# A change to a kernel

A Trainium2 kernel in Tile. Each change is traced through the code before it is run; then its result is given, and at the end why.

## The inputs

From the reference program:

~~~python
D_MODEL = 1024
BATCH = 1
SEQ = 512
DEPTH = 2
N_META = 16
CHUNK = 64
SUB = 16
RET_HEADS = 4
RET_DK = 128
RET_DV = 128
GLA_HEADS = 4
GLA_DK = 64
GLA_DV = 128
GLA_GATE_RANK = 16
GLA_TAU = 16.0
D_FF = 2816
CONV_W = 3
ROPE_BASE = 10000.0
EPS = 1e-6
RET_QK = RET_HEADS * RET_DK
RET_V = RET_HEADS * RET_DV
GLA_QK = GLA_HEADS * GLA_DK
GLA_V = GLA_HEADS * GLA_DV
D_MIX = RET_V + GLA_V
IN_SPLITS = (RET_QK, RET_QK, RET_V, RET_V, GLA_QK, GLA_QK, GLA_V, GLA_V, GLA_GATE_RANK)
IN_WIDTH = 2 * RET_QK + 2 * RET_V + 2 * GLA_QK + 2 * GLA_V + GLA_GATE_RANK
kernel_name = "hybrid_retention_gla_convffn"
_drawn_inputs = setup_inputs
def setup_inputs(seed: int = 0) -> dict:
    key = jax.random.key(seed)
    ks = jax.random.split(key, 18)
    nrm = lambda k, shape, s: jax.random.normal(k, shape, jnp.float32) * s
    gain = lambda k, shape: 1.0 + 0.02 * jax.random.normal(k, shape, jnp.float32)
    return {
        "x": nrm(ks[0], (BATCH, SEQ, D_MODEL), 1.0),
        "meta_tokens": nrm(ks[1], (N_META, D_MODEL), 1.0),
        "pre_mix_norm": gain(ks[2], (DEPTH, D_MODEL)),
        "w_in": nrm(ks[3], (DEPTH, D_MODEL, IN_WIDTH), D_MODEL ** -0.5),
        "gla_gate_w2": nrm(ks[4], (DEPTH, GLA_GATE_RANK, GLA_QK), GLA_GATE_RANK ** -0.5),
        "gla_gate_b": nrm(ks[5], (DEPTH, GLA_QK), 0.1),
        "ret_norm_w": gain(ks[6], (DEPTH, RET_V)),
        "gla_norm_w": gain(ks[7], (DEPTH, GLA_V)),
        "w_out": nrm(ks[8], (DEPTH, D_MIX, D_MODEL), D_MIX ** -0.5),
        "post_mix_norm": gain(ks[9], (DEPTH, D_MODEL)),
        "pre_ffn_norm": gain(ks[10], (DEPTH, D_MODEL)),
        "ffn_up": nrm(ks[11], (DEPTH, D_MODEL, 2 * D_FF), D_MODEL ** -0.5),
        "ffn_conv_w": nrm(ks[12], (DEPTH, CONV_W, 2 * D_FF), CONV_W ** -0.5),
        "ffn_conv_b": nrm(ks[13], (DEPTH, 2 * D_FF), 0.02),
        "ffn_down": nrm(ks[14], (DEPTH, D_FF, D_MODEL), D_FF ** -0.5),
        "post_ffn_norm": gain(ks[15], (DEPTH, D_MODEL)),
    }
def setup_inputs(seed=0):
    import zlib
    import numpy as np
    out = dict(_drawn_inputs(seed))
    spreads = {}
    factors = {'ret_norm_w': 2.885, 'gla_norm_w': 3.08, 'post_ffn_norm': 2.822}
    for name, (base, spread) in spreads.items():
        noise = np.random.default_rng([zlib.crc32(name.encode()), seed]).standard_normal(out[name].shape)
        drawn = base * np.exp(spread * noise) if base else spread * noise
        out[name] = __import__('jax').numpy.asarray(drawn.astype(out[name].dtype))
    for name, factor in factors.items():
        out[name] = (out[name] * factor).astype(out[name].dtype)
    return out
~~~

## The kernel

This version passes the check below. Parts that the changes do not touch are left out, as marked.

~~~python
import math
from contextlib import ExitStack
import concourse.bass as bass
import concourse.tile as tile
from concourse import mybir
from concourse._compat import with_exitstack
F16 = mybir.dt.float16
F32 = mybir.dt.float32
U8 = mybir.dt.uint8
AF = mybir.ActivationFunctionType
ALU = mybir.AluOpType
P = 128
NMETA = 16
SEQ = 512
L = NMETA + SEQ
D = 1024
KD = D // P
DEPTH = 2
INW = 3600
DFF = 2816
KF = DFF // P
NH = 4
# ... lines 23 to 25 left out
CHUNKS = [(0, 128), (128, 128), (256, 128), (384, 128), (512, 16)]
HALF = 256
SPLIT = 232
WN = max(272, L - SPLIT)
LEVELS = [1, 2, 4, 8, 16, 32, 64]
SX = 8.0
SW = 128.0
SA = 8.0
IXW = 1.0 / (SX * SW)
IW = 1.0 / SW
TICK = 2
STAGES = (8, 5)
# ... lines 38 to 44 stand in the diff
IAW = 1.0 / (SA * SW)
C_RQ, C_RK, C_RV, C_RG, C_GQ, C_GK, C_GV, C_GR, C_GA = 0, 512, 1024, 1536, 2048, 2304, 2560, 3072, 3584
R_PRE, R_POST, R_PREF, R_POSTF, R_RET, R_GLA, R_GB = 0, 16, 32, 48, 64, 72, 80
NROW = 84
TILES = [("ga", 0)] + [(nm, h) for nm, n in (("gk", 2), ("gq", 2), ("gv", 4)) for h in range(n)]
TILES += [(nm, 2 * i + j) for i in range(2) for nm in ("rk", "rq", "rv") for j in range(2)]
TILES += [(nm, h) for nm in ("gr", "rg") for h in range(4)]
QAHEAD = 8
WFIRST = 6
HK = KF // 2
HT = SEQ // 2
# ... lines 56 to 61 stand in the diff
    t = pool.tile([shape[0], -(-n * size // CELL) * CELL // size], dt, tag=tag, name=name, **({"bufs": bufs} if bufs else {}))[:, :n]
    names = "abcdef"[: len(shape) - 1]
    return t if len(names) == 1 else t.rearrange(f"p ({' '.join(names)}) -> p {' '.join(names)}", **dict(zip(names, shape[1:])))
class Block:
    def __init__(self, kern, layer, src, nk, c0, w):
        self.kern, self.src, self.nk, self.c0, self.w = kern, src, nk, c0, w
        self.unit = self.st = None
# ... lines 69 to 75 stand in the diff
    def fetch(self):
        if self.unit is not None:
            return
        nc = self.kern.nc
        if self.st is None:
# ... lines 81 to 90 stand in the diff
            for j in range(1, self.unit.shape[2]):
                nc.gpsimd.tensor_copy(out=self.unit[:, :, j], in_=self.unit[:, :, 0])
class Quarter:
    FROM = {"w11": (0, 0), "t1": (0, 1), "t2": (1, 1), "w22": (1, 1), "t3": (0, 1), "w21": (1, 0), "t4": (1, 0)}
# ... lines 95 to 101 stand in the diff
        st = st[:, : self.nk]
        a, b = self.FROM[self.what]
        r0 = (a * HK + self.kk) * P
        load = self.kern.nc.sync.dma_start(st, self.src[r0 : r0 + self.nk * P, 512 * b : 512 * b + 512].rearrange("(k p) c -> p k c", p=P))
        self.kern.tc.keep_in_program_order(load)
        return st
    def fetch(self):
        if self.unit is not None:
            return
        kern, nc, kk = self.kern, self.kern.nc, self.kk
        add = lambda to, x: nc.vector.tensor_tensor(out=to, in0=to, in1=x, op=ALU.add)
        if self.what == "w11":
            x = self.acc["w11", kk] = self.load(kern.w11_place(kk))
        elif self.what == "w22":
            x = self.acc["w22", kk] = self.load()
        elif self.what == "w21":
            x = self.load()
# ... lines 119 to 125 stand in the diff
        nc.vector.scalar_tensor_tensor(out=self.unit[:, 1], in0=x, scalar=SW, in1=self.unit[:, 0], op0=ALU.mult, op1=ALU.subtract)
class Kern:
    def __init__(self, ctx, tc, a):
        self.tc, self.nc, self.a = tc, tc.nc, a
        nc = self.nc
# ... lines 131 to 137 stand in the diff
        self.pmm = pool("pmm", 3, space=bass.MemoryType.PSUM)
# ... lines 139 to 144 stand in the diff
        for _ in range(n):
            i = 0
            while i < len(self.bg):
                try:
                    if next(self.bg[i]) is None:
# ... lines 150 to 153 left out
    def finish(self, gen):
        if gen in self.bg:
            self.bg.remove(gen)
        for _ in gen:
            pass
    def drain(self):
        while self.bg:
            self.tick(TICK)
# ... lines 162 to 168 stand in the diff
        return "stage%d" % layer, "st", STAGES[layer]
# ... lines 170 to 189 stand in the diff
            at += n
# ... lines 191 to 196 stand in the diff
    def first_gains(self, r0):
        nc = self.nc
        pt = self.mx([P, 16], "ptc")
        nc.tensor.transpose(pt, r0[:16, :], self.ident[:16, :16])
        nc.vector.tensor_copy(self.par[:, 0:16], pt)
        nc.vector.tensor_scalar(out=self.pars[:, 0:16], in0=pt, scalar1=SX, scalar2=None, op0=ALU.mult)
    def gains(self):
        nc, a = self.nc, self.a
        rows = [self.g([P, P], F32, "rows") for i in range(5)]
        for nm, off in (("post_mix_norm", R_POST), ("pre_ffn_norm", R_PREF), ("post_ffn_norm", R_POSTF),
                        ("ret_norm_w", R_RET), ("gla_norm_w", R_GLA), ("gla_gate_b", R_GB)):
            n = 2 * a[nm].shape[1] // P
            nc.sync.dma_start(rows[0][off - 16 : off - 16 + n, :], a[nm].rearrange("l (t p) -> (l t) p", p=P))
# ... lines 210 to 215 left out
        n = NROW - 16
        nc.tensor.transpose(pt[:, :n], rows[0][:n, :], self.ident[:n, :n])
        for i in range(4):
            nc.tensor.transpose(pt[:, 96 + 88 * i : 96 + 88 * (i + 1)], rows[1 + i][:88, :], self.ident[:88, :88])
        nc.vector.tensor_copy(self.par[:, 16:], pt[:, :n])
        nc.vector.tensor_scalar(out=self.pars[:, 16:], in0=pt[:, :32], scalar1=SX, scalar2=None, op0=ALU.mult)
        nc.vector.tensor_copy(self.cvec, pt[:, 96 : 96 + 352])
        yield
    def mixer_constants(self):
        nc, a, c = self.nc, self.a, self.const
        mf = self.g([P, len(LEVELS), 64], F32, "maskf")
# ... lines 227 to 241 stand in the diff
        t = self.sm([P, 10], "rs_t")
        r = self.sm([P, 10], "rs_r")
        if not isinstance(eps, float):
            nc.vector.tensor_tensor(out=t[:w, :n], in0=ss, in1=eps, op=ALU.add)
        else:
            nc.vector.tensor_scalar(out=t[:w, :n], in0=ss, scalar1=scale, scalar2=eps, op0=ALU.mult, op1=ALU.add)
        nc.gpsimd.tensor_tensor(out=r[:w, :n], in0=t[:w, :n], in1=self.mhalf[:w, :n], op=ALU.pow)
        return r
    def split(self, dst, src, n0, n1):
        self.nc.scalar.activation(dst[:, 0, n0:n1], src, AF.Copy)
        self.nc.vector.tensor_tensor(out=dst[:, 1, n0:n1], in0=src, in1=dst[:, 0, n0:n1], op=ALU.subtract)
    def token_rstd(self, acc, n0, n1, out):
        nc = self.nc
        n = n1 - n0
        nk = -(-n // P)
        w = -(-n // nk)
        at = [min(i * w, n - w) for i in range(nk)]
        st = self.mx([P, 8], "nst")
        for i, c0 in enumerate(at):
            nc.tensor.matmul(st[:w, i : i + 1], acc[:, c0 : c0 + w], self.ones[:, :1], start=True, stop=True)
        r = self.rstd(st[:w, :nk], nk, 1.0 / D, EPS, w)
        yield
        bc = self.mx([P, WN], "nbc")
        for i, c0 in enumerate(at):
            self.spread(bc[:, c0 : c0 + w], r[:w, i : i + 1], w)
        out.append(bc)
    def sumsq(self, acc, k, src, n, last):
        nc = self.nc
        if k == 0:
            nc.scalar.activation(acc[:, :n], src, AF.Square)
        else:
            sq = self.sm([P, WN], "sq", bufs=3)
            nc.scalar.activation(sq[:, :n], src, AF.Square)
            eng = nc.vector if last else nc.gpsimd
            eng.tensor_tensor(out=acc[:, :n], in0=acc[:, :n], in1=sq[:, :n], op=ALU.add)
    def norms(self, m, acc, xh, n0, n1, rpost, rpre):
        nc = self.nc
        n = n1 - n0
        yield
        out = []
        yield from self.token_rstd(acc, n0, n1, out)
        bc = out[0]
# ... lines 284 to 290 stand in the diff
            if k in (3, 6):
                yield
        yield
        yield from self.token_rstd(acc2, n0, n1, out)
        yield from self.scaled(out[1], xh, n0, n1, rpre)
    def product(self, ps, units, rhs, n0, n1):
# ... lines 297 to 299 left out
        for i, ((w, kk), x) in enumerate(zip(units, rhs)):
            nc.tensor.matmul(ps[:, :n], w[:, 0, kk, :], x[:, 0, n0:n1], start=i == 0, stop=False)
            nc.tensor.matmul(ps[:, :n], w[:, 0, kk, :], x[:, 1, n0:n1], start=False, stop=False)
            nc.tensor.matmul(ps[:, :n], w[:, 1, kk, :], x[:, 0, n0:n1], start=False, stop=i == tot - 1)
            if i % 8 == 7 and i + 1 < tot:
                self.tick(self.rate)
    def load_x(self):
        nc, a = self.nc, self.a
        self.xh = self.next_xh()
        nc.vector.memset(self.ss, 1.0)
        self.xs = []
        for t, (c0, w) in enumerate(CHUNKS):
            xt = [self.g([P, 512], F32, "xt") for _ in range(2)]
            for i in range(2):
# ... lines 314 to 317 left out
                else:
                    nc.sync.dma_start(xt[i][:w, :], a["x"][0, c0 - NMETA : c0 - NMETA + w, sl])
            self.xs.append(xt)
# ... lines 321 to 328 left out
    def start(self):
        nc = self.nc
        rows = self.load_x()
        nc.scalar.activation(self.first, self.mhalf, AF.Square)
        wu = self.mx([P, P], "warm")
        for _ in range(WARM):
# ... lines 335 to 349 left out
    def squares(self, t, y):
        nc = self.nc
        w = CHUNKS[t][1]
        for i in range(2):
            x, acc = self.xs[t][i][:w], self.ss[:w, 2 * t + i : 2 * t + i + 1]
# ... lines 355 to 362 left out
    def first_part(self, k, ys, t0, t1, n0, n1):
# ... lines 364 to 366 left out
        for t in range(t0, t1):
            c0, w = CHUNKS[t]
# ... lines 369 to 373 left out
    def first_xh(self, t0, t1, n0, n1):
# ... lines 375 to 382 left out
        for t, r in zip(range(t0, t1), rs):
            c0, w = CHUNKS[t]
# ... lines 385 to 401 left out
    def raw_h(self, t0, t1, n0, n1):
        nc = self.nc
        for k in range(KD):
            pt = self.mx([P, WN], "pth")
            for t in range(t0, t1):
                c0, w = CHUNKS[t]
# ... lines 408 to 411 left out
    def plan(self):
        a = self.a
        self.blocks, self.key = [], {}
# ... lines 415 to 418 left out
        for l in range(DEPTH):
            for nm, h in TILES:
                add((l, nm, h), a["w_in"][l], KD, *((C_GA, 16) if nm == "ga" else (cols[nm] + P * h, P)))
            for i in range(KD):
                add((l, "out", i), a["w_out"][l], KD, P * i, P)
            for i in range(KF):
                add((l, "upa", i), a["ffn_up"][l], KD, P * i, P)
                add((l, "upg", i), a["ffn_up"][l], KD, DFF + P * i, P)
            if l < DEPTH - 1:
                for i in range(KD):
                    for kk, nk in KPARTS:
                        add((l, "dn", i, kk), a["ffn_down"][l][kk * P : (kk + nk) * P], nk, P * i, P)
            else:
                acc = {}
                for group in PRODUCTS:
                    for kk in range(0, HK, 2):
                        for what in group:
                            self.key[l, "dn", what, kk] = len(self.blocks)
                            self.blocks.append(Quarter(self, a["ffn_down"][l], what, kk, min(2, HK - kk), acc))
    def block(self, *key, ahead=AHEAD):
        i = self.key[key]
        for j in range(i, min(len(self.blocks), i + ahead)):
            if j < i + self.blocks[j].ahead:
                self.blocks[j].fetch()
        return self.blocks[i].unit
    def project(self, u, evac, half, base=0):
        n0, n1 = ((base, SPLIT), (SPLIT, L))[half]
        ps = self.mm([P, WN], "pj")
        self.product(ps, [(u, k) for k in range(KD)], self.xh, n0, n1)
        evac(ps[:, : n1 - n0], n0, n1)
    def project_rank(self, u, out, half):
        nc = self.nc
        n0, n1 = ((0, SPLIT), (SPLIT, L))[half]
        ps = self.mm([P, WN], "pj")
        n = n1 - n0
        for k in range(KD):
            for i in range(2):
                nc.tensor.matmul(ps[:, :n], u[:, k].rearrange("p j i c -> p (j i c)"), self.xh[k][:, i, n0:n1], start=k + i == 0, stop=k + i == KD)
        nc.scalar.activation(out[:, n0:n1], ps[:, :n], AF.Copy, scale=IXW)
    def vt_evac(self, vt):
        return lambda ps, n0, n1: self.nc.scalar.activation(vt[:, n0:n1], ps, AF.Copy, scale=IXW)
    def v_natural(self, vt, ret):
# ... lines 461 to 467 stand in the diff
            nc.tensor.transpose(pt[:, j, :], vt[:, j * P : (j + 1) * P], self.ident)
        nc.tensor.transpose(pt2[:w, :], vt[:, L - w : L], self.ident)
        if ret is None:
            nc.scalar.activation(vn, pt, AF.Copy)
            nc.scalar.activation(vnt, pt2[:w, :], AF.Copy)
        else:
            up = self.decay[:, 0, ret, :]
            for j in range(4):
                nc.scalar.activation(vn[:, j, :], pt[:, j, :], AF.Copy, scale=up[:, j : j + 1])
            nc.scalar.activation(vnt, pt2, AF.Copy, scale=up[:, 4:5])
        return lambda j: vn[:, j, :] if j < 4 else vnt
    def k_natural(self, kT):
# ... lines 480 to 482 left out
        for j in range(4):
            nc.tensor.transpose(pt[:, j, :], kT[:, j * P : (j + 1) * P], self.ident)
        nc.scalar.activation(kn, pt, AF.Copy)
        return kn
    def head_out(self, heads):
        nc = self.nc
        n = len(heads)
        os = [self.mx([P, 4, P], "o") for _ in heads]
        o2s = [self.mx([P, P], "o2") for _ in heads]
        for (intra, _, _, vn, *_), o in zip(heads, os):
            for i in range(4):
                nc.tensor.matmul(o[:, i, :], intra(i), vn(i), start=i == 0, stop=i == 0, skip_group_check=i > 0)
        for i in range(1, 5):
            c0, wi = CHUNKS[i]
            for (_, qT, sn, *_), o, o2 in zip(heads, os, o2s):
                dst = o[:, i, :] if i < 4 else o2[:wi]
                nc.tensor.matmul(dst, qT[:, c0 : c0 + wi], sn[:, i - 1, :], start=i == 4, stop=i < 4, skip_group_check=i < 4)
        for (intra, _, _, vn, *_), o2 in zip(heads, o2s):
            nc.tensor.matmul(o2[:16], intra(4), vn(4), start=False, stop=True)
        src = lambda h, i: os[h][:, i, :] if i < 4 else o2s[h][:16]
        yield
        mv = self.sm([P, n, 5, 2], "mv")
        nc.gpsimd.memset(mv[:, :, 4, :], 1.0)
# ... lines 506 to 512 stand in the diff
        if ret:
            r = self.rstd(mv[:, 0, :, 1], 5, 1.0, self.decay[:, 1, heads[0][-1], :])
        else:
            q = self.sm([P, n, 5], "ms")
            nc.vector.tensor_tensor(out=q, in0=mv[:, :, :, 0], in1=mv[:, :, :, 0], op=ALU.mult)
            nc.vector.tensor_tensor(out=q, in0=q, in1=mv[:, :, :, 1], op=ALU.add)
            r = self.rstd(q.rearrange("p h i -> p (h i)"), 5 * n, 1.0, EPS * 64.0)
# ... lines 520 to 526 stand in the diff
                to = on[:, i, :] if i < 4 else ont
                rr = r[:wi, 5 * h + i : 5 * h + i + 1]
                if ret:
                    nc.vector.tensor_scalar(out=to, in0=src(h, i), scalar1=mv[:wi, h, i, 0:1], scalar2=rr, op0=ALU.subtract, op1=ALU.mult)
                else:
                    nc.vector.tensor_scalar(out=to, in0=src(h, i), scalar1=rr, scalar2=None, op0=ALU.mult)
        for (on, ont), (*_, wcol, gate, slot, _) in zip(onvs, heads):
            while gate[0] is None:
                yield "waits"
            merged = self.merged[slot] = self.g([P, 2, L], F16, "merged")
            for t0, t1, n0, n1 in [(0, 2, 0, HALF), (2, 5, HALF, L)]:
                yield
                pt = self.mx([P, WN], "pto")
                for t in range(t0, t1):
                    c0, w = CHUNKS[t]
                    nc.tensor.transpose(pt[:, c0 - n0 : c0 - n0 + w], on[:, t, :] if t < 4 else ont, self.ident[:w, :w])
                t = self.sm([P, WN], "tmp")
                w = n1 - n0
                nc.vector.scalar_tensor_tensor(out=t[:, :w], in0=pt[:, :w], scalar=self.par[:, wcol : wcol + 1], in1=gate[0][:, n0:n1],
                                               op0=ALU.mult, op1=ALU.mult)
                self.split(merged, t[:, :w], n0, n1)
    def rope(self, ps, dst, n0, n1):
        nc = self.nc
        n = n1 - n0
        b = self.sm([P, WN], "tmp")
        nc.vector.tensor_tensor(out=dst[:, n0:n1], in0=ps, in1=self.cosT[:, n0:n1], op=ALU.mult)
        nc.scalar.activation(b[0:64, :n], ps[64:128], AF.Copy)
        nc.scalar.activation(b[64:128, :n], ps[0:64], AF.Copy)
        nc.vector.tensor_tensor(out=b[:, :n], in0=b[:, :n], in1=self.sinT[:, n0:n1], op=ALU.mult)
        nc.gpsimd.tensor_tensor(out=dst[:, n0:n1], in0=dst[:, n0:n1], in1=b[:, :n], op=ALU.add)
# ... lines 557 to 563 stand in the diff
        nc.tensor.matmul(pst, kT[:, L - P : L], qT[:, 512:528], start=True, stop=True)
        nc.vector.tensor_tensor(out=dg, in0=ps, in1=self.tri[:, None, :P].to_broadcast([P, 4, P]), op=ALU.mult)
        nc.vector.tensor_tensor(out=dt, in0=pst, in1=self.tri[:, P:], op=ALU.mult)
        yield
        res["kn"] = self.k_natural(kT)
        res["in"] = lambda i: dg[:, i, :] if i < 4 else dt
        yield
    def ret_states(self, kn, vn, res):
        nc = self.nc
        sn = res["sn"] = self.g([P, 4, P], F32, "sn")
        ps = self.mx([P, P], "kv")
        for c in range(4):
            nc.tensor.matmul(ps, kn[:, c, :], vn(c), start=c == 0, stop=True, skip_group_check=c > 0)
            nc.scalar.activation(sn[:, c, :], ps, AF.Copy)
            if c % 2:
                yield
    def gla_states(self, kn, tot, vn, res):
        nc = self.nc
        sn = res["sn"] = self.g([P, 4, P], F32, "sn")
        ps = self.mx([P, 4, P], "kv")
# ... lines 584 to 587 left out
        nc.scalar.activation(sn[:, 0, :], ps[:, 0, :], AF.Copy)
# ... lines 589 to 592 left out
    def gate_logits(self, l, gaT):
        nc = self.nc
        nbs, es = [[self.g([P, L], F32, nm) for _ in range(2)] for nm in ("nl", "ne")]
        parts = [(pr, n0, n1, self.mx([P, WN], "z")) for n0, n1 in ((0, SPLIT), (SPLIT, L)) for pr in range(2)]
        for i, (pr, n0, n1, z) in enumerate(parts):
            rows = slice(32 * i, 32 * i + 32)
            nc.tensor.matmul(z[:, : n1 - n0], self.w2[rows, pr * P : (pr + 1) * P], gaT[rows, n0:n1], start=True, stop=True)
        for pr, n0, n1, z in parts:
            col = R_GB + 2 * l + pr
            bias, zz = self.par[:, col : col + 1], z[:, : n1 - n0]
            nc.scalar.activation(es[pr][:, n0:n1], zz, AF.Abs, bias=bias)
            nc.vector.tensor_scalar(out=nbs[pr][:, n0:n1], in0=zz, scalar1=bias, scalar2=0.0, op0=ALU.add, op1=ALU.min)
        return list(zip(nbs, es))
    def gla_decay(self, nb, e, res):
        nc = self.nc
        yield
        nc.scalar.activation(e, e, AF.Exp, scale=-1.0)
# ... lines 610 to 612 left out
        a = res["a"] = self.g([P, L], F32, "a")
        nc.scalar.activation(a, nb, AF.Exp, scale=0.25 / TAU)
# ... lines 615 to 617 left out
    def level_scores(self, li, x, dg, dt):
        nc = self.nc
        lv = LEVELS[li]
        v = lambda t: t.rearrange("p (b two l) -> p b two l", two=2, l=lv)
        pbs = [self.mx([P, 512], "lps") for _ in range(2)]
        for c in range(5 if lv <= 8 else 4):
            c0, w = CHUNKS[c]
            for i, j in ((0, 0), (0, 1), (1, 0)):
                for h in range(2):
                    hs = slice(64 * h, 64 * h + 64)
                    q = v(x[hs, j, c0 : c0 + w])[:, :, 1, :]
                    dst = pbs[h][:, 64 * c : 64 * c + 64] if c < 4 else pbs[h][:16, 256:264]
                    nc.tensor.matmul(dst, x[hs, i, c0 : c0 + w], q, start=(i, j) == (0, 0), stop=i == 1)
        for h in range(2):
            pb = pbs[h]
            ps, pst = pb[:, :256].rearrange("p (c t) -> p c t", c=4), pb[:16, 256:264]
            if lv == 64:
                nc.vector.copy_predicated(dg[h][:, :, 64:128], self.mask[:, li, None, :].to_broadcast([P, 4, 64]), ps)
            else:
                o4 = dg[h].rearrange("p c (b two l) -> p c b two l", two=2, l=lv)[:, :, :, 1, :]
                m4 = self.mask[:, li, None, :].rearrange("p o (b l) -> p o b l", l=lv).to_broadcast([P, 4, 64 // lv, lv])
                nc.vector.copy_predicated(o4, m4, ps.rearrange("p c (b l) -> p c b l", l=lv))
            if lv <= 8:
                o4 = dt[:, h].rearrange("p (b two l) -> p b two l", two=2, l=lv)[:, :, 1, :]
                m4 = self.mask[:16, li, :8].rearrange("p (b l) -> p b l", l=lv)
                nc.vector.copy_predicated(o4, m4, pst.rearrange("p (b l) -> p b l", l=lv))
    def gla_scores(self, kq, a, res):
# ... lines 645 to 651 stand in the diff
            for h in range(2):
                hs = slice(64 * h, 64 * h + 64)
                dst = pss[h][:, c, :] if c < 4 else ptl[h][:16]
                nc.tensor.matmul(dst, kT[hs, c0 : c0 + w], qT[hs, c0 : c0 + w], start=True, stop=True)
        for h in range(2):
            nc.vector.tensor_tensor(out=dg[h], in0=pss[h], in1=idb, op=ALU.mult)
            nc.vector.tensor_tensor(out=dt[:, h], in0=ptl[h][:16], in1=self.ident[:16, :16], op=ALU.mult)
        yield
        nc.vector.tensor_tensor(out=qT, in0=qT, in1=a, op=ALU.mult)
        tots = self.g([P, L], F32, "tots")
        tot, toff = a, 0
        xs = {}
        for step in range(len(LEVELS) + 1):
            if step < len(LEVELS):
                lv = LEVELS[step]
                n = L if lv <= 8 else 512
                nb = n // (2 * lv)
                v = lambda t: t.rearrange("p (b two l) -> p b two l", two=2, l=lv)
                x = xs[step] = self.g([P, 2, n], F16, "lvx")
                k0 = v(kT[:, :n])
                p0, b0, t0, l0 = [list(d) for d in k0.ap]
                both = bass.AP(tensor=k0.tensor, offset=k0.offset, ap=[p0, b0, [L + lv, 2], l0])
                nc.scalar.activation(v(x[:, 0]), both, AF.Copy)
# ... lines 675 to 685 left out
            yield
        res["kn"], res["tot"] = self.k_natural(kT), tot
        res["in"] = [lambda i: dg[0][:, i, :] if i < 4 else dt[:, 0, :], lambda i: dg[1][:, i, :] if i < 4 else dt[:, 1, :]]
        yield
# ... lines 690 to 697 stand in the diff
        out, vnat, gates = {}, {}, {("gr", h): [None] for h in range(4)} | {("rg", h): [None] for h in range(4)}
        def evac(nm, h):
            def f(ps, n0, n1):
                if (nm, h) not in out:
                    out[nm, h] = self.g([P, L], F32, nm)
                    if base and nm in ("rq", "gr", "rg"):
                        nc.gpsimd.memset(out[nm, h][:, :base], 0.0)
                t = out[nm, h]
                if nm in ("rk", "rq"):
                    self.rope(ps, t, n0, n1)
                else:
                    nc.scalar.activation(t[:, n0:n1], ps, AF.Silu if nm in gates_n else AF.Copy, scale=IXW)
# ... lines 710 to 716 stand in the diff
                nc.gpsimd.memset(kq[pr][:, 1, :base], 0.0)
        def gla(pr):
            res = {}
            yield from self.gla_decay(*logits[pr], res)
            yield from self.gla_scores(kq[pr], res["a"], res)
            heads = (2 * pr, 2 * pr + 1)
# ... lines 723 to 725 left out
            yield from self.head_out([(res["in"][h], kq[pr][64 * h : 64 * h + 64, 1, :], res["sn"][64 * h : 64 * h + 64], vnat["gv", hd],
# ... lines 727 to 734 left out
        def vtr(key):
            yield
            vnat[key] = self.v_natural(out[key], key[1] if key[0] == "rv" else None)
            yield
        def done(nm, h):
            if (nm, h) == ("gq", 1):
# ... lines 741 to 743 left out
            elif nm in ("gv", "rv"):
                self.bg.insert(0, vtr((nm, h)))
            elif nm == "rq":
                self.spawn(ret(h))
            elif nm in gates_n:
# ... lines 749 to 757 stand in the diff
            else:
                self.project(self.block(l, nm, h), evac(nm, h), half, base if nm in ("rq", "gq", "gr", "rg") else 0)
            if half:
                done(nm, h)
            self.tick(TICK)
        self.rate = 1
        self.drain()
    def halves(self, l):
# ... lines 766 to 772 stand in the diff
        for n0, n1 in self.halves(l):
            acc = self.sm([P, WN], "acc", bufs=4)
            for ct in range(KD):
# ... lines 776 to 783 stand in the diff
        self.finish(gens[0])
        self.xh, self.later = xh, gens[1]
    def ffn_up(self, l):
        nc = self.nc
        base = 0 if l < DEPTH - 1 else 14
        lo = 0 if l < DEPTH - 1 else NMETA
        av = []
        us = {}
        def conv(u, c, col):
            ci = lambda i: 88 + (l * 3 + i) * 44 + col
            nc.scalar.activation(c[:, lo:L], u[:, lo:], AF.Identity, scale=self.cvec[:, ci(2) : ci(2) + 1],
                                 bias=self.cvec[:, l * 44 + col : l * 44 + col + 1])
            for i in (1, 0):
                d = 2 - i
                to = c[:, max(lo, d) :]
                nc.vector.scalar_tensor_tensor(out=to, in0=u[:, max(lo, d) - d : L - d], scalar=self.cvec[:, ci(i) : ci(i) + 1],
                                               in1=to, op0=ALU.mult, op1=ALU.add)
        def one(key, i, half):
# ... lines 802 to 808 stand in the diff
            nc.scalar.activation(u[:, n0:n1], ps[:, : n1 - n0], AF.Copy, scale=IXW)
            self.tick()
        pend = []
        keep, parts = {}, {nm: [None] * HK for nm in ("x11", "x12", "x22", "s1", "s2", "s3", "s4")}
        def quarters(col, ca, cg):
            halves = lambda t: t[:, lo:].rearrange("p (h n) -> p h n", h=2)
# ... lines 815 to 825 stand in the diff
                sub(f[:, 1], f[:, 0], f[:, 2])
                groups = [(f[:, :2], ("x11", "s3"), "early")]
            else:
                f, e = cell(self.keep, [P, 5, HT], F32, "kl", "kl", 2), keep["f"][:, j]
                nc.vector.scalar_tensor_tensor(out=f[:, :2], in0=halves(ca), scalar=SA, in1=halves(cg), op0=ALU.mult, op1=ALU.mult)
# ... lines 831 to 833 left out
                groups = [(f[:, 2:], ("s1", "s2", "s4"), "sums"), (f[:, :2], ("x12", "x22"), "late")]
            for src, names, to in groups:
                t = keep[to][:, j] if to == "sums" else keep[to][:, j].rearrange("p (i n) t -> p i n t", i=2)
                nc.scalar.activation(t[:, 0], src, AF.Copy)
                nc.vector.tensor_tensor(out=t[:, 1], in0=src, in1=t[:, 0], op=ALU.subtract)
# ... lines 839 to 846 stand in the diff
            flush()
            pend.append((col, ca, cg))
        def flush():
            while pend:
                col, ca, cg = pend.pop()
                if l == DEPTH - 1:
# ... lines 853 to 861 stand in the diff
                one("upg", i, half)
                if half:
                    finish(i)
            if half == 0:
                self.finish(self.later)
        for i in range(ULEAD, KF):
            for half in range(2):
                one("upa", i, half)
                one("upg", i, half)
            finish(i)
        flush()
# ... lines 873 to 879 stand in the diff
        gens = []
        for g in range(2):
            for half, (n0, n1) in enumerate(hv):
                for ct in range(4 * g, 4 * g + 4):
                    ps = self.mm([P, WN], "pd")
                    units = []
                    for kk, nk in KPARTS:
# ... lines 887 to 894 stand in the diff
                    self.finish(gens[-1])
        self.finish(gens[0])
# ... lines 897 to 903 stand in the diff
        ss = self.sso
        def multiply(*products):
            for kk in range(0, HK, 2):
                for what, x, pss, more in products:
                    u = self.block(l, "dn", what, kk)
                    for s, ps in pss.items():
                        for k in range(kk, min(kk + 2, HK)):
                            xa, xb = (x[k][:, i, P * s : P * s + P] for i in range(2))
                            mm = lambda x, w, **kw: nc.tensor.matmul(ps, x, w, skip_group_check=more, **kw)
                            mm(xa, u[:, 0, k - kk, :], start=k == 0 and not more, stop=False)
                            mm(xa, u[:, 1, k - kk, :], start=False, stop=False)
                            mm(xb, u[:, 0, k - kk, :], start=False, stop=k == HK - 1)
                self.tick()
        def copies(pss):
            out = []
            for ps in pss.values():
                out.append(self.g([P, 512], F32, "part"))
                nc.scalar.activation(out[-1], ps, AF.Copy, scale=IAW)
            return out
        def result(t, i, ps, y, sign=1.0, op=ALU.add):
            src, scale = ps, IAW
            if y is not None:
                src, scale = ys[t][i], 1.0
                nc.vector.scalar_tensor_tensor(out=src, in0=ps, scalar=sign * IAW, in1=y, op0=ALU.mult, op1=op)
            sq = self.g([P, 512], F32, "sqo")
            nc.scalar.activation(sq, src, AF.Square, scale=scale, accum_out=ss[:, 2 * t + i : 2 * t + i + 1])
            nc.vector.scalar_tensor_tensor(out=ys[t][i], in0=src, scalar=scale, in1=gbc[i], op0=ALU.mult, op1=ALU.mult)
        def final(t):
            s = self.sm([P, 1], "sst")
            nc.vector.tensor_tensor(out=s, in0=ss[:, 2 * t : 2 * t + 1], in1=ss[:, 2 * t + 1 : 2 * t + 2], op=ALU.add)
# ... lines 934 to 938 left out
        def residual(t):
            c0 = NMETA + P * t
            hps[t] = []
            for i in range(2):
                hp = self.mx([P, 4, P], "hp")
                for k in range(4):
                    nc.tensor.transpose(hp[:, k, :], self.h[:, 4 * i + k, c0 : c0 + P], self.ident)
# ... lines 946 to 968 left out
    def run(self):
# ... lines 970 to 974 left out
        for gen in (self.later, self.gains(), self.mixer_constants(), self.raw_h(0, 2, 0, HALF)):
            self.spawn(gen)
        for l in range(DEPTH):
            self.mixer(l)
            self.out_proj(l)
            av = self.ffn_up(l)
# ... lines 981 to 990 left out
def _constants():
    import numpy as np
    c = {"c_ident": np.eye(P, dtype=np.float32)}
    half = 64
# ... lines 995 to 1003 left out
    key = s[:, :, None] + np.array([0, P, 2 * P, 3 * P, L - P])
# ... lines 1005 to 1028 left out
~~~

## The check

Each version is built for the chip and then run in the instruction-level simulator with its race detector on. The run must end, and the outputs must be finite and agree with the reference within bounds. A version can fail by a data race, a semaphore race, a deadlock, NaN or inf, wrong values, a read of memory that it has not written, or a refusal by the build. The simulator fills memory that was never written with NaN and refuses most reads of bytes that still belong to an earlier tile. Tile gives a tile its slot at its first write; tiles of one tag take their slots in the order in which the code first writes them, while other ready work may be reordered; a deadlock over slots is found when the kernel is built.

## Change 1, to the kernel above

~~~diff
--- before.py
+++ after.py
@@ -38,7 +38,7 @@
 UNITS = 10
 SLOTS = 41
 AHEAD = 10
-LEAD = 7
+LEAD = (7, 10)
 ULEAD = 5
 MIX = (3, 7)
 WARM = 20
@@ -56,6 +56,8 @@
 PRODUCTS = (("w11", "t1"), ("t2",), ("w22", "t3"), ("w21",), ("t4",))
 KPARTS = ((0, 8), (8, 8), (16, 6))
 CELL = 1056
+KINDS = (("rs_t", 10, 4), ("rs_r", 10, 4), ("sst", 1, 4))
+MIXKINDS = (("vnt", P, 6), ("mv", 20, 4), ("bst", 6, 8), ("ms", 10, 4), ("ont", P, 8), ("dgrt", 16, 4), ("dgt", 32, 2))
 def cell(pool, shape, dt, tag, name, bufs=None):
     n = math.prod(shape[1:])
     size = 2 if dt == F16 else 4
@@ -69,7 +71,10 @@
         self.ahead = 99
         self.layer = layer
     def load(self):
-        st = self.st = cell(self.kern.stage, [P, self.nk, self.w], F32, *self.kern.stage_of(self.layer))
+        if self.w < P:
+            st = self.st = self.kern.rank.rearrange("p (k c) -> p k c", c=self.w)
+        else:
+            st = self.st = cell(self.kern.stage, [P, KD, self.w], F32, *self.kern.stage_of(self.layer))[:, : self.nk]
         load = self.kern.nc.sync.dma_start(st, self.src[:, self.c0 : self.c0 + self.w].rearrange("(k p) c -> p k c", p=P))
         if self.layer:
             self.kern.tc.keep_in_program_order(load)
@@ -81,10 +86,10 @@
             self.load()
         st = self.st
         if self.w < P:
-            self.unit = cell(self.kern.wpool, [P, self.nk, P // (2 * self.w), 2, self.w], F16, "unit", "unit")
+            self.unit = cell(self.kern.wpool, [P, self.nk, P // (2 * self.w), 2, self.w], F16, "unit", "unit", UNITS)
             u = self.unit[:, :, 0].rearrange("p k i c -> p i k c")
         else:
-            u = self.unit = cell(self.kern.wpool, [P, 2, self.nk, self.w], F16, "unit", "unit")
+            u = self.unit = cell(self.kern.wpool, [P, 2, KD, self.w], F16, "unit", "unit", UNITS)[:, :, : self.nk]
         nc.scalar.activation(u[:, 0], st, AF.Copy, scale=SW)
         nc.vector.scalar_tensor_tensor(out=u[:, 1], in0=st, scalar=SW, in1=u[:, 0], op0=ALU.mult, op1=ALU.subtract)
         if self.w < P:
@@ -95,7 +100,7 @@
     def __init__(self, kern, src, what, kk, nk, acc):
         self.kern, self.src, self.what, self.kk, self.nk, self.acc = kern, src, what, kk, nk, acc
         self.unit = None
-        self.ahead = QAHEAD
+        self.ahead = QAHEAD if what not in ("w11", "t1") or kk < WFIRST else min(QAHEAD, WFIRST + 1)
     def load(self, st=None):
         if st is None:
             st = cell(self.kern.stage, [P, 2, 512], F32, *self.kern.stage_of(DEPTH))
@@ -119,7 +124,7 @@
         else:
             x = self.acc.pop(("w22", kk)) if self.what == "t3" else self.acc["w11", kk]
             add(x, self.load())
-        self.unit = cell(kern.wpool, [P, 2, 2, 512], F16, "unit", "unit")[:, :, : self.nk]
+        self.unit = cell(kern.wpool, [P, 2, 2, 512], F16, "unit", "unit", UNITS)[:, :, : self.nk]
         high = nc.scalar.activation(self.unit[:, 0], x, AF.Copy, scale=SW)
         if self.what in ("w11", "t1"):
             kern.tc.keep_in_program_order(high)
@@ -131,7 +136,7 @@
         pool = lambda name, bufs, **kw: ctx.enter_context(tc.tile_pool(name=name, bufs=bufs, **kw))
         self.const = pool("const", 1)
         self.stage = pool("stage", 1)
-        self.wpool = pool("wpool", UNITS)
+        self.wpool = pool("wpool", 1)
         self.gen = pool("gen", SLOTS)
         self.keep = pool("keep", 12)
         self.small = pool("small", 4)
@@ -139,6 +144,7 @@
         self.pmx = pool("pmx", 5, space=bass.MemoryType.PSUM)
         self.bg = []
         self.rate = 1
+        self.rings = {}
     def spawn(self, gen):
         self.bg.append(gen)
     def tick(self, n=1):
@@ -162,7 +168,7 @@
     def g(self, shape, dt=F32, name="g"):
         return cell(self.gen, shape, dt, "g", name)
     def next_xh(self):
-        xh = self.keep.tile([P, KD, 2, L], F16, tag="xh", name="xh", bufs=1)
+        xh = self.xroom.bitcast(F16).rearrange("p (k i n) -> p k i n", k=KD, i=2)
         return [xh[:, k] for k in range(KD)]
     def stage_of(self, layer):
         layer = min(layer, DEPTH - 1)
@@ -170,20 +176,31 @@
     def w11_place(self, kk):
         if kk < WFIRST:
             return cell(self.keep, [P, 2, 512], F32, "w11", "w11", WFIRST // 2)
-        if kk == WFIRST:
-            self.wrest = self.keep.tile([P, HK - WFIRST, 512], F32, tag="xh", name="wrest", bufs=1)
-        return self.wrest[:, kk - WFIRST : min(kk + 2, HK) - WFIRST]
+        rest = self.xroom[:, : (HK - WFIRST) * 512].rearrange("p (k c) -> p k c", c=512)
+        return rest[:, kk - WFIRST : min(kk + 2, HK) - WFIRST]
     def sm(self, shape, name, dt=F32, bufs=None):
-        return self.small.tile(shape, dt, tag=name, name=name, **({"bufs": bufs} if bufs else {}))
+        if name not in self.rings:
+            return self.small.tile(shape, dt, tag=name, name=name, **({"bufs": bufs} if bufs else {}))
+        room, at, size, count, used = self.rings[name]
+        self.rings[name][-1] += 1
+        at += used % count * size
+        t = room[: shape[0], at : at + math.prod(shape[1:])]
+        names = "abc"[: len(shape) - 1]
+        return t if len(names) == 1 else t.rearrange(f"p ({' '.join(names)}) -> p {' '.join(names)}", **dict(zip(names, shape[1:])))
+    def ring(self, room, kinds):
+        at = 0
+        for name, size, count in kinds:
+            self.rings[name] = [room, at, size, count, 0]
+            at += size * count
     def mm(self, shape, name="mm"):
         return self.pmm.tile(shape, F32, tag="mm", name=name)
     def mx(self, shape, name="mx"):
         return self.pmx.tile(shape, F32, tag="mx", name=name)
     def constants(self):
         nc, a, c = self.nc, self.a, self.const
-        widths = (("h", KD * L), ("ident", P), ("ones", P), ("mhalf", 10), ("par", NROW), ("pars", 48), ("cvec", 4 * 88), ("ss", 10), ("first", 10),
-                  ("mask", len(LEVELS) * 16), ("decay", 2 * NH * 5), ("sso", 8))
-        every = c.tile([P, sum(n for _, n in widths)], F32, name="every")
+        widths = (("h", KD * L), ("xroom", KD * L), ("ident", P), ("ones", P), ("mhalf", 10), ("par", NROW), ("pars", 48), ("cvec", 4 * 88), ("ss", 10), ("first", 10),
+                  ("w2", 256), ("rank", KD * 16), ("tri", P + 16), ("mask", len(LEVELS) * 16), ("decay", 2 * NH * 5), ("sso", 8), ("rooms", sum(n * c for _, n, c in KINDS)))
+        every = cell(c, [P, sum(n for _, n in widths)], F32, "every", "every")
         at = 0
         for nm, n in widths:
             setattr(self, nm, every[:, at : at + n])
@@ -191,6 +208,7 @@
         self.h = self.h.rearrange("p (k n) -> p k n", k=KD)
         self.mask = self.mask.bitcast(U8).rearrange("p (l c) -> p l c", l=len(LEVELS))
         self.decay = self.decay.rearrange("p (a h c) -> p a h c", a=2, h=NH)
+        self.ring(self.rooms, KINDS)
         nc.gpsimd.memset(self.ones, 1.0)
         nc.gpsimd.memset(self.mhalf, -0.5)
         nc.sync.dma_start(self.ident, a["c_ident"])
@@ -227,15 +245,12 @@
         nc.sync.dma_start(mf, a["c_mask"].rearrange("p (l c) -> p l c", l=len(LEVELS)))
         nc.gpsimd.tensor_copy(out=self.mask, in_=mf)
         nc.sync.dma_start(self.decay, a["c_decay"])
+        nc.sync.dma_start(self.tri, a["c_tri"])
         yield
     def tables(self):
         nc, a = self.nc, self.a
-        self.cosT = self.g([P, L], F32, "cosT")
-        self.sinT = self.g([P, L], F32, "sinT")
-        self.tri = self.g([P, P + 16], F32, "tri")
         nc.sync.dma_start(self.cosT, a["c_cos"])
         nc.sync.dma_start(self.sinT, a["c_sin"])
-        nc.sync.dma_start(self.tri, a["c_tri"])
         yield
     def rstd(self, ss, n, scale, eps, w=P):
         nc = self.nc
@@ -284,7 +299,7 @@
         acc2 = self.sm([P, WN], "acc", bufs=4)
         for k in range(KD):
             t = self.sm([P, WN], "tmp")
-            nc.vector.scalar_tensor_tensor(out=t[:, :n], in0=m[k][:, n0:n1], scalar=self.par[:, rpost + k : rpost + k + 1],
+            nc.vector.scalar_tensor_tensor(out=t[:, :n], in0=m[:, k, n0:n1], scalar=self.par[:, rpost + k : rpost + k + 1],
                                            in1=bc[:, :n], op0=ALU.mult, op1=ALU.mult)
             nc.gpsimd.tensor_tensor(out=self.h[:, k, n0:n1], in0=self.h[:, k, n0:n1], in1=t[:, :n], op=ALU.add)
             self.sumsq(acc2, k, self.h[:, k, n0:n1], n, True)
@@ -461,7 +476,7 @@
         nc = self.nc
         vn = self.g([P, 4, P], F32, "vn")
         w = 16 if ret is None else P
-        vnt = self.sm([w, P], "vnt", bufs=6)
+        vnt = self.sm([w, P], "vnt")
         pt = self.mx([P, 4, P], "ptv")
         pt2 = self.mx([P, P], "ptv2")
         for j in range(4):
@@ -506,7 +521,7 @@
         for h in range(n):
             for i in range(5):
                 wi = CHUNKS[i][1]
-                st = self.sm([P, 6], "bst", bufs=8)
+                st = self.sm([P, 6], "bst")
                 nc.vector.bn_stats(out=st[:wi], in_=src(h, i))
                 nc.vector.bn_aggr(out=mv[:wi, h, i, :], in_=st[:wi])
         ret = heads[0][-1] is not None
@@ -520,7 +535,7 @@
         yield
         onvs = []
         for h in range(n):
-            on, ont = self.g([P, 4, P], F32, "on"), self.sm([16, P], "ont", bufs=8)
+            on, ont = self.g([P, 4, P], F32, "on"), self.sm([16, P], "ont")
             onvs.append((on, ont))
             for i in range(5):
                 wi = CHUNKS[i][1]
@@ -557,7 +572,7 @@
     def ret_scores(self, kT, qT, res):
         nc = self.nc
         dg = self.g([P, 4, P], F32, "dgr")
-        dt = self.sm([P, 16], "dgrt", bufs=4)
+        dt = self.sm([P, 16], "dgrt")
         ps, pst = self.mx([P, 4, P], "rs"), self.mx([P, 16], "rst")
         for c in range(4):
             nc.tensor.matmul(ps[:, c, :], kT[:, c * P : (c + 1) * P], qT[:, c * P : (c + 1) * P], start=True, stop=True)
@@ -645,7 +660,7 @@
         nc = self.nc
         kT, qT = kq[:, 0, :], kq[:, 1, :]
         dg = [self.g([P, 4, P], F32, "dg") for _ in range(2)]
-        dt = self.sm([16, 2, 16], "dgt", bufs=2)
+        dt = self.sm([16, 2, 16], "dgt")
         idb = self.ident[:, None, :].to_broadcast([P, 4, P])
         pss, ptl = [self.mx([P, 4, P], "d0") for _ in range(2)], [self.mx([P, 16], "ptl") for _ in range(2)]
         for c, (c0, w) in enumerate(CHUNKS):
@@ -690,8 +705,10 @@
     def mixer(self, l):
         nc = self.nc
         self.merged = [None] * KD
+        room = cell(self.keep, [P, 6 * L + sum(n * c for _, n, c in MIXKINDS)], F32, "av", "room", 1)
+        self.cosT, self.sinT = room[:, 4 * L : 5 * L], room[:, 5 * L : 6 * L]
+        self.ring(room[:, 6 * L :], MIXKINDS)
         gaT = self.g([P, L], F32, "gaT")
-        self.w2 = self.g([P, 256], F32, "w2")
         for i in range(8):
             nc.sync.dma_start(self.w2[16 * i : 16 * (i + 1), :], self.a["gla_gate_w2"][l])
         logits = []
@@ -710,7 +727,7 @@
             return f
         base = 0 if l < DEPTH - 1 else 14
         gates_n = ("gr", "rg")
-        kq = [cell(self.gen, [P, 2, L], F32, "kq", "kq", 2) for _ in range(2)]
+        kq = [room[:, 2 * L * pr : 2 * L * (pr + 1)].rearrange("p (i n) -> p i n", i=2) for pr in range(2)]
         for pr in range(2):
             out["gk", pr], out["gq", pr] = kq[pr][:, 0, :], kq[pr][:, 1, :]
             if base:
@@ -749,9 +766,10 @@
                 gates[nm, h][0] = out[nm, h]
         self.spawn(self.tables())
         self.rate = TICK
-        seq = [(t, 0) for t in TILES[:LEAD]] + [(t, 1) for t in TILES[:LEAD]] + [(t, hf) for t in TILES[LEAD:] for hf in range(2)]
+        lead = LEAD[l]
+        seq = [(t, 0) for t in TILES[:lead]] + [(t, 1) for t in TILES[:lead]] + [(t, hf) for t in TILES[lead:] for hf in range(2)]
         for i, ((nm, h), half) in enumerate(seq):
-            if i == LEAD:
+            if i == lead:
                 self.finish(self.later)
             if nm == "ga":
                 self.project_rank(self.block(l, nm, h), gaT, half)
@@ -766,7 +784,9 @@
         return ((0 if l < DEPTH - 1 else 14, SPLIT), (SPLIT, L))
     def out_proj(self, l):
         nc = self.nc
-        m = [self.g([P, L], F32, "m") for _ in range(KD)]
+        size = KD * L if l < DEPTH - 1 else HK * 2 * HT
+        self.room = cell(self.keep, [P, size], F32, "m%d" % l, "m", 1)
+        m = self.room[:, : KD * L].rearrange("p (k n) -> p k n", k=KD)
         xh = self.next_xh()
         order = [4, 5, 6, 7, 0, 1, 2, 3]
         gens = []
@@ -776,8 +796,8 @@
                 u = self.block(l, "out", ct)
                 ps = self.mm([P, WN], "po")
                 self.product(ps, [(u, k) for k in order], [self.merged[k] for k in order], n0, n1)
-                nc.scalar.activation(m[ct][:, n0:n1], ps[:, : n1 - n0], AF.Copy, scale=IW)
-                self.sumsq(acc, ct, m[ct][:, n0:n1], n1 - n0, ct == KD - 1)
+                nc.scalar.activation(m[:, ct, n0:n1], ps[:, : n1 - n0], AF.Copy, scale=IW)
+                self.sumsq(acc, ct, m[:, ct, n0:n1], n1 - n0, ct == KD - 1)
                 self.tick()
             gens.append(self.norms(m, acc, xh, n0, n1, R_POST + 8 * l, R_PREF + 8 * l))
             self.finish(gens[-1])
@@ -802,7 +822,7 @@
             n0, n1 = self.halves(l)[half]
             unit = self.block(l, key, i)
             if half == 0:
-                us[key, i] = self.g([P, L], F32, "u")
+                us[key, i] = cell(self.gen, [P, L], F32, "u", "u", 2 * ULEAD)
             u = us[key, i]
             ps = self.mm([P, WN], "pu")
             self.product(ps, [(unit, k) for k in range(KD)], self.xh, n0, n1)
@@ -815,11 +835,12 @@
             sub = lambda out, x, y: nc.vector.tensor_tensor(out=out, in0=x, in1=y, op=ALU.subtract)
             j = col % HK
             if col == 0:
-                big = lambda n, dt, nm: self.keep.tile([P, HK, n, HT], dt, tag=nm, name=nm, bufs=1)
-                keep.update(f=big(3, F32, "fk"), early=big(4, F16, "fa"))
+                f = cell(self.keep, [P, 5, HK, HT], F32, "fk", "fk", 1)
+                view = lambda t, n: t.rearrange("p n j t -> p (n j t)").rearrange("p (j n t) -> p j n t", j=HK, n=n)
+                keep.update(f=view(f[:, :3], 3), early=view(f[:, 3:].bitcast(F16), 4))
                 keep["sums"] = keep["f"].rearrange("p j n t -> p j (n t)").bitcast(F16).rearrange("p j (i n t) -> p j i n t", i=2, n=3)
             if col == HK:
-                keep["late"] = self.keep.tile([P, HK, 4, HT], F16, tag="fb", name="fb", bufs=1)
+                keep["late"] = self.room.bitcast(F16)[:, : HK * 4 * HT].rearrange("p (j n t) -> p j n t", j=HK, n=4)
             if col < HK:
                 f = keep["f"][:, j]
                 nc.vector.scalar_tensor_tensor(out=f[:, 0::2], in0=halves(ca), scalar=SA, in1=halves(cg), op0=ALU.mult, op1=ALU.mult)
@@ -839,8 +860,7 @@
                 for i, nm in enumerate(names):
                     parts[nm][j] = t[:, :, i]
         def finish(col):
-            ca = self.g([P, L], F32, "ca")
-            cg = self.g([P, L], F32, "cg")
+            ca, cg = (cell(self.gen, [P, L], F32, "c", nm, 3) for nm in ("ca", "cg"))
             conv(us.pop(("upa", col)), ca, col)
             nc.scalar.activation(ca[:, lo:], ca[:, lo:], AF.Gelu_apprx_tanh)
             conv(us.pop(("upg", col)), cg, KF + col)
@@ -853,9 +873,10 @@
                     quarters(col, ca, cg)
                     continue
                 nc.vector.scalar_tensor_tensor(out=cg[:, lo:], in0=ca[:, lo:], scalar=SA, in1=cg[:, lo:], op0=ALU.mult, op1=ALU.mult)
-                t = self.g([P, 2, L], F16, "ffa")
-                self.split(t, cg[:, lo:], lo, L)
-                av.append(t)
+                if col == 0:
+                    keep["av"] = self.keep.tile([P, KF, 2, L], F16, tag="av", name="av", bufs=1)
+                self.split(keep["av"][:, col], cg[:, lo:], lo, L)
+                av.append(keep["av"][:, col])
         for half in range(2):
             for i in range(ULEAD):
                 one("upa", i, half)
@@ -873,7 +894,7 @@
         return av or parts
     def ffn_down(self, l, av):
         nc = self.nc
-        m = [self.g([P, L], F32, "m") for _ in range(KD)]
+        m = self.keep.tile([P, KD, L], F32, tag="m", name="m", bufs=1)
         xh = self.next_xh()
         accs = [self.sm([P, WN], "acc", bufs=4) for _ in range(2)]
         hv = ((0, SPLIT), (SPLIT, L))
@@ -887,8 +908,8 @@
                         u = self.block(l, "dn", ct, kk, ahead=12 if half == 0 else AHEAD)
                         units += [(u, k) for k in range(nk)]
                     self.product(ps, units, av, n0, n1)
-                    nc.scalar.activation(m[ct][:, n0:n1], ps[:, : n1 - n0], AF.Copy, scale=IAW)
-                    self.sumsq(accs[half], ct, m[ct][:, n0:n1], n1 - n0, ct == KD - 1)
+                    nc.scalar.activation(m[:, ct, n0:n1], ps[:, : n1 - n0], AF.Copy, scale=IAW)
+                    self.sumsq(accs[half], ct, m[:, ct, n0:n1], n1 - n0, True)
                     self.tick()
                 if g == 1:
                     gens.append(self.norms(m, accs[half], xh, n0, n1, R_POSTF + 8 * l, R_PRE + 8 * (l + 1)))
@@ -897,7 +918,8 @@
         self.xh, self.later = xh, gens[1]
     def last_down(self, l, av):
         nc = self.nc
-        gbc = [self.g([P, 512], F32, "gbc") for _ in range(2)]
+        c0 = (HK - WFIRST) * 512
+        gbc = [self.xroom[:, c0 + 512 * i : c0 + 512 * (i + 1)] for i in range(2)]
         for i in range(2):
             nc.gpsimd.dma_start(gbc[i], self.a["post_ffn_norm"][l : l + 1, 512 * i : 512 * (i + 1)].to_broadcast([P, 512]))
         ys = [[self.g([P, 512], F32, "yo") for _ in range(2)] for _ in range(4)]
~~~

### Trace

**Step 1. The hunks.**
- `LEAD` becomes (7, 10).
- `KINDS` and `MIXKINDS` size fixed rings.
- `Block.load` stages narrow blocks in `rank`; other stage and unit tiles always have KD rows, sliced to `nk`.
- `Quarter.ahead` is lowered for w11/t1 with kk >= 6.
- `wpool` gets bufs 1, with `UNITS` passed per tile.
- `next_xh`, the late part of w11 and `gbc` become views of `xroom`.
- `sm` hands out ring views.
- `every` also holds `w2`, `rank`, `tri`, `xroom` and `rooms`.
- `tri` loads in `mixer_constants`.
- The mixer `room` (tag "av") holds kq, cosT, sinT and rings.
- `m` becomes one tile; `late` lies in `self.room`; `early` lies in the `fk` tile.
- `u` and `c` get tags of 10 and 3; layer 0's `av` is one tile.
- `sumsq` in `ffn_down` moves to Vector.

**Step 2. Shapes.** `xroom` is KD * L = 4224 fp32, or 8448 F16 = 8 * 2 * 528. The w11 rest takes 5 * 512 = 2560 and `gbc` runs 2560 to 3584, inside 4224. `self.room` in layer 1 is 11 * 2 * 256 = 5632 fp32 = 11264 F16 = 11 * 4 * 256 for `late`, and `m` needs 4224. `f[:, 3:]` holds 2 * 11 * 256 fp32 = 11264 F16 for `early`; `f[:, :3]` is disjoint. `rank` is 8 * 16 = 128. All views fit.

**Step 3. Does w11 overwrite xh too early?** Since `xroom` is one tile, a w11 load traced before a projection would give that projection wrong data. Let D be the first Quarter. The order is w11 0, t1 0, w11 2, t1 2, w11 4, t1 4, w11 6 at D+6. The guard is `if j < i + self.blocks[j].ahead`. The last up block is i = D-1, and w11 6 has ahead min(8, 7) = 7: D+6 < D+6 is false. At i = D it holds, when every `xh` read has been traced. t1 6 at D+7 goes at i = D+1. The old value 8 would have admitted D+6 at i = D-1; `WFIRST + 1` closes this. Tile's access history orders the DMA after the matmuls, and `gbc` likewise.

**Step 4. xh between layers.** `out_proj` multiplies `self.merged`, not `xh`, so `norms` may write `xroom` there. `ffn_down` multiplies `av`. Both call `self.finish(gens[-1])` before the next readers. No old reader is traced after a new write.

**Step 5. LEAD 10 against ten units.** In layer 1 the first ten tiles run half 0, so units 0 to 9 all stay live for half 1. Block 10's unit waits for unit 0, released by `ga` half 1. That needs only unit 0 and `xh`. Loads kept in program order stop behind the five stage slots, but no half-1 product of tiles 0 to 9 needs a later load. Ten slots are exactly enough.

**Step 6. rk 0 half 0 now comes at i = 9.** It reads `cosT`. `tables` is spawned before the loop; `self.later` in layer 1 is already run out and the mixer ended with `drain`. `self.tick(TICK)` after tile 0 reaches `tables`, whose two DMAs are thus traced before rope. Part of `tick` is left out; the printed `next(self.bg[i])` suffices with `tables` first. Layer 0 keeps 7.

**Step 7. Rings.** A ring wraps without a release, so a late reader would see new data.
- `vnt`: gv 0-3, then rv 0-3, is 8 uses of 6 slots; rv 2 takes gv 0's slot. Layer 1, after gq 1 half 1, gives about 50 ticks before rv 2 is done, of which about 12 serve `vtr`. gla(0) stands before gla(1) and the ret generators and takes roughly 16 steps (decay, one plus eight plus one in scores, states) to the `vn(4)` matmul. Its read is traced first. Layer 0 has about 56 ticks.
- `ont`: 2 + 2 + 4 = 8 of 8. `dgrt`: 4 of 4. `dgt`: 2 of 2. `ms`: 2 of 4.
- `mv`: 6 of 4, but it is finished with before the `yield "waits"` on gates.
- `bst` is consumed in the same trip.
- `rs_t`/`rs_r`: `r` lives over one yield in `head_out` and `token_rstd`. How many `first_xh` holds is in left-out lines.

**Step 8. Tag "av".** Layer 0's room, then `av` (46464 bytes), then layer 1's room share one slot. `av` is first written in a flush after the mixer drained, and the second room after `ffn_down`. Each release comes from work that does not need the next tile. The hand-built `both` AP steps L + lv inside `kq`, still 2L contiguous.

**Step 9. Three slots for ca/cg.** In `finish(1)`, ca1 takes the third slot and cg1 needs ca0's, which is read by `flush()` traced after conv of cg1. Can it lock? The flush of column 0 reads only ca0 and cg0 and writes its own tile, so it is ready while cg1 waits. Vector and Scalar work may be reordered and the flush is not kept in order. Ca0 frees and cg1 proceeds. At each later column the same holds. `u` has 10 slots for ULEAD * 2 tiles, freed by conv.

**Step 10. Space.** In layer 1 that flush first writes `fk`. Bytes, if all are live: every 40128, units 42240, stage 21120, room 23232, fk 57024, u 21120, c 6336: 211200. The limit is about 208 KiB. It fits, narrowly, with small tiles dead. The passing version's own tags exceed 208 KiB if simply summed, so reuse over time is at work and a total for the whole kernel cannot be formed.

**Step 11. New names.** `w2` is filled by eight DMAs in each mixer before `gate_logits`; `tri` once in `mixer_constants`, ahead of any ret. `rank` is written by the load before its activation. `late` overwrites `m` after `norms` is finished. Vector adds in `sumsq` are on SBUF and start at partition 0.

**Step 12. Weighing.** No fault was established. The riskiest new access is the w11 write into `xroom`, closed by `min(QAHEAD, WFIRST + 1)`. The remaining doubt is a slot or space deadlock around `fk` and the three `c` slots, then a ring wrap in unprinted startup lines. The forecast is a pass.

Verdict before the run: it passes the check (chance of passing: 73 in 100).

### Result

The version passed the check. It also gave the right result on a Trainium2 chip.

## Why change 1 passed

A near version produced NaN or inf:

~~~text
NonfiniteError: every_79 has 434 nan elements, 1.5553325688073394%
~~~

From that version to this one:

~~~diff
--- before.py
+++ after.py
@@ -35,5 +35,5 @@
 IW = 1.0 / SW
 TICK = 2
-STAGES = (8,5)
+STAGES = (8, 5)
 UNITS = 10
 SLOTS = 41
@@ -101,5 +101,5 @@
         self.kern, self.src, self.what, self.kk, self.nk, self.acc = kern, src, what, kk, nk, acc
         self.unit = None
-        self.ahead = QAHEAD
+        self.ahead = QAHEAD if what not in ("w11", "t1") or kk < WFIRST else min(QAHEAD, WFIRST + 1)
     def load(self, st=None):
         if st is None:
@@ -861,5 +861,5 @@
                     parts[nm][j] = t[:, :, i]
         def finish(col):
-            ca, cg = (cell(self.gen, [P, L], F32, "c", nm, 4) for nm in ("ca", "cg"))
+            ca, cg = (cell(self.gen, [P, L], F32, "c", nm, 3) for nm in ("ca", "cg"))
             conv(us.pop(("upa", col)), ca, col)
             nc.scalar.activation(ca[:, lo:], ca[:, lo:], AF.Gelu_apprx_tanh)
~~~

In the printed code, `next_xh` and `w11_place` both return views of `self.xroom`, so no slot release separates layer 1's last `xh` from the late w11 weights. Order comes only from where accesses are traced: a load traced before a projection overwrites that projection's operand.

Let D be the first Quarter. w11 with kk = 6 is D+6. `min(QAHEAD, WFIRST + 1)` is 7, so `j < i + self.blocks[j].ahead` is false at D-1, the last up block, and first true at D, in `last_down`, after every `xh` read.

The near version gave it 8. At D-1, D+6 < D+7 holds, and `one` calls `self.block` before `self.product`. The DMA then fills the first 1024 fp32 columns, which are 2048 F16: all of `xh[0]` (1056) and most of `xh[1]`.

The message fits. 434 elements at 1.5553% is 27904 = 128 * 218, and layer 1's half 0 is 14 to 232, 218 wide. Weights read as F16 have arbitrary low halves, of which about 1/32 are non-finite, so about 1/64 of all elements: 436. The matmul operand of upg 21, half 0, is the likely reader.

In the earlier passing kernel `wrest` was a separate tile of tag "xh" with bufs=1, and waited for release.

The trace in hindsight. Step 3 decided it: it showed that the old value 8 would admit D+6 at i = D-1, which is exactly the near version, and it named the line that prevents it.

The result settles the doubts kept in step 12: the three `c` slots of step 9 build and run, the layer 1 space of step 10 suffices, and no ring wrap of step 7 gave a wrong value. Step 7's "about 50 ticks" and "roughly 16 steps" were estimates, and its `rs_t`/`rs_r` check stopped at left-out lines of `first_xh`. Step 6 leaned on a partly printed `tick`, and step 10 assumed "small tiles dead" without a full sum.

To carry over. When a change replaces separate tiles of one tag by views of one fixed buffer, work out the earliest loop index at which prefetch traces the new write, and check that every read of the old contents is traced before it.
